# A change to a kernel

A Trainium2 kernel in raw Bass. Each change is traced through the code before it is run; then its result is given, and at the end why.

## The inputs

From the reference program:

~~~python
D_MODEL = 1024
BATCH = 1
SEQ = 2048
DEPTH = 1
HEAD_DIM = 64
ATTN_WIDTH = D_MODEL // 2
N_HEADS = ATTN_WIDTH // HEAD_DIM
N_KV_HEADS = 2
KV_GROUP = N_HEADS // N_KV_HEADS
KV_WIDTH = N_KV_HEADS * HEAD_DIM
WINDOW = 128
ATTN_BLOCK = 128
ROPE_THETA = 10000.0
NEG_INF = -1e30
LRU_WIDTH = D_MODEL - ATTN_WIDTH
LRU_BLOCKS = 8
LRU_BLOCK_DIM = LRU_WIDTH // LRU_BLOCKS
CONV_WIDTH = 4
LRU_C = 8.0
MIX_WIDTH = ATTN_WIDTH + LRU_WIDTH
IN_WIDTH = ATTN_WIDTH + 2 * KV_WIDTH + 2 * LRU_WIDTH
N_EXPERTS = 64
TOP_K = 8
N_GROUPS = 8
TOPK_GROUPS = 4
D_EXPERT = D_MODEL // 4
ROUTED_SCALE = 2.5
MOE_BLOCK = 128
ALPHA = (2.0 * DEPTH) ** 0.25
BETA = (8.0 * DEPTH) ** -0.25
NORM_EPS = 1e-5
kernel_name = "hymba_swa_rglru_moe_deepnorm"
_drawn_inputs = setup_inputs
def setup_inputs(seed: int = 0) -> dict:
    key = jax.random.key(seed)
    ks = jax.random.split(key, 32)
    L = DEPTH
    f32 = jnp.float32
    def nrm(k, shape, scale):
        return jax.random.normal(k, shape, f32) * scale
    u = jax.random.uniform(ks[8], (L, LRU_WIDTH), f32, minval=0.9, maxval=0.999)
    s = u ** (1.0 / LRU_C)
    lam = jnp.log(s) - jnp.log1p(-s)
    return {
        "x": nrm(ks[0], (BATCH, SEQ, D_MODEL), 1.0),
        "w_in": nrm(ks[1], (L, D_MODEL, IN_WIDTH), D_MODEL ** -0.5),
        "conv_w": nrm(ks[2], (L, CONV_WIDTH, LRU_WIDTH), CONV_WIDTH ** -0.5),
        "conv_b": nrm(ks[3], (L, LRU_WIDTH), 0.02),
        "w_rg": nrm(ks[4], (L, LRU_BLOCKS, LRU_BLOCK_DIM, LRU_BLOCK_DIM), LRU_BLOCK_DIM ** -0.5),
        "b_rg": nrm(ks[5], (L, LRU_WIDTH), 0.02),
        "w_ig": nrm(ks[6], (L, LRU_BLOCKS, LRU_BLOCK_DIM, LRU_BLOCK_DIM), LRU_BLOCK_DIM ** -0.5),
        "b_ig": nrm(ks[7], (L, LRU_WIDTH), 0.02),
        "lam": lam,
        "sinks": nrm(ks[9], (L, N_HEADS), 0.5),
        "g_attn": 1.0 + nrm(ks[10], (L, ATTN_WIDTH), 0.02),
        "g_lru": 1.0 + nrm(ks[11], (L, LRU_WIDTH), 0.02),
        "w_out": nrm(ks[12], (L, MIX_WIDTH, D_MODEL), MIX_WIDTH ** -0.5 * BETA),
        "ln1_g": 1.0 + nrm(ks[13], (L, D_MODEL), 0.02),
        "ln1_b": nrm(ks[14], (L, D_MODEL), 0.02),
        "w_router": nrm(ks[15], (L, D_MODEL, N_EXPERTS), D_MODEL ** -0.5),
        "e_bias": nrm(ks[16], (L, N_EXPERTS), 0.01),
        "w_gate": nrm(ks[17], (L, N_EXPERTS, D_MODEL, D_EXPERT), D_MODEL ** -0.5),
        "w_up": nrm(ks[18], (L, N_EXPERTS, D_MODEL, D_EXPERT), D_MODEL ** -0.5),
        "w_down": nrm(ks[19], (L, N_EXPERTS, D_EXPERT, D_MODEL), D_EXPERT ** -0.5 * BETA),
        "ws_gate": nrm(ks[20], (L, D_MODEL, D_EXPERT), D_MODEL ** -0.5),
        "ws_up": nrm(ks[21], (L, D_MODEL, D_EXPERT), D_MODEL ** -0.5),
        "ws_down": nrm(ks[22], (L, D_EXPERT, D_MODEL), D_EXPERT ** -0.5 * BETA),
        "ln2_g": 1.0 + nrm(ks[23], (L, D_MODEL), 0.02),
        "ln2_b": nrm(ks[24], (L, D_MODEL), 0.02),
    }
def setup_inputs(seed=0):
    import zlib
    import numpy as np
    out = dict(_drawn_inputs(seed))
    spreads = {}
    factors = {'b_rg': 4.924, 'b_ig': 4.215, 'sinks': 4.88, 'ln2_g': 2.912, 'ln2_b': 2.849}
    for name, (base, spread) in spreads.items():
        noise = np.random.default_rng([zlib.crc32(name.encode()), seed]).standard_normal(out[name].shape)
        drawn = base * np.exp(spread * noise) if base else spread * noise
        out[name] = __import__('jax').numpy.asarray(drawn.astype(out[name].dtype))
    for name, factor in factors.items():
        out[name] = (out[name] * factor).astype(out[name].dtype)
    return out
~~~

## The kernel

This version passes the check below. Parts that the changes do not touch are left out, as marked.

~~~python
from contextlib import ExitStack
import numpy as np
import concourse.bass as bass
from concourse import mybir
P = 128
D = 1024
SEQ = 2048
TILES = SEQ // P
KC = D // P
HD = 64
HEADS = 8
KVH = 2
ATT = 512
LRU = 512
LC = LRU // P
TAPS = 4
# ... lines 17 to 26 left out
FE = 256
# ... lines 28 to 32 left out
EPS = 1e-5
# ... lines 34 to 78 left out
def mixer(nc, x, w_in, conv_w, conv_b, w_rg, b_rg, w_ig, b_ig, lam, sinks, g_attn, g_lru,
# ... lines 80 to 83 left out
    with ExitStack() as ctx:
        def sb(name, shape, dt=F):
            return ctx.enter_context(nc.sbuf_tensor(name, shape, dt))
        def sem(name):
            spent.append(nc.alloc_semaphore(name=name))
            return spent[-1]
# ... lines 90 to 106 left out
        sp = sb("sp", [P, 8, LC])
# ... lines 108 to 118 left out
        S = sb("S", [P, HEADS, P])
# ... lines 120 to 360 left out
        def _(act):
            with nc.allow_non_contiguous_dma("small constants"):
                act.dma_start(lamc, lam[0].rearrange("(c p) -> p c", p=P)).then_inc(ident_lam_in, 16)
                act.dma_start(rows[0:TAPS * LC, :], conv_w[0].rearrange("k (c p) -> (k c) p", p=P)).then_inc(rows_in, 16)
                for i, v in ((0, conv_b), (1, b_rg), (2, b_ig), (4, g_lru)):
                    at = (TAPS + i) * LC
                    act.dma_start(rows[at:at + LC, :], v[0].rearrange("(c p) -> c p", p=P)).then_inc(rows_in, 16)
                at = (TAPS + 3) * LC
# ... lines 369 to 445 left out
            def previous(i, r):
# ... lines 447 to 449 left out
                nc.scalar.activation(heads_of[r], psS.tile[:, :, :, 0:P], ACT.Identity,
                                     bias=0.0 if i else first[:]).then_inc(prev_s, 1)
# ... lines 452 to 555 left out
        def _(dve):
            def low_x(t, g):
                u = T["x", t, g]
                dve.wait_ge(xhi_s, GROUP * g + t + 1)
                at = slice(t * P, (t + 1) * P)
# ... lines 561 to 665 left out
            def scores_max(i):
# ... lines 667 to 674 left out
                nc.vector.tensor_tensor(ds, nm, nsink[:], ALU.subtract).then_inc(ds_s, 1)
# ... lines 676 to 788 left out
            for c in range(WO_EARLY):
                dve.wait_ge(wohi_s, c + 1)
                nc.vector.tensor_tensor(wo_lo[:, c, :], wo_view(raw_gu)[:, c, :], wo_hi[:, c, :],
                                        ALU.subtract).then_inc(wolo_s, 1)
            sums(GROUPS - 1)
        @block.tensor
        def _(pe):
# ... lines 796 to 917 left out
            def halves(b, g):
# ... lines 919 to 969 left out
    def wait(self, eng, sem, behind=0, per=1, of=None):
# ... lines 971 to 996 left out
def loads_ahead(eng, steps, load, store, last_store=None):
# ... lines 998 to 1006 left out
def output_and_route(nc, passed, x, w_out, ln1_g, ln1_b, w_router, e_bias, ident, before_h, mixed, ssa, ssl,
                     htab, hT_d, mask, cum, raw_gu, raw_d, wo_hi, wo_lo, early, prefetch, row_out, hT_out, wt_out, acc, kept_out, spent, ahead, load_consts):
    wohi_s, wolo_s, mixed_in = early[1:]
    s_hi, s_lo, psG, psA, shared_in, hi_s, lo_s, first_in, gu_s = ahead
    HALF = KC // 2
    used_up = []
    routes = [(t, 2) for t in range(0, TILES, 2)]
    with ExitStack() as ctx:
# ... lines 1015 to 1018 left out
        def sem(name):
            used_up.append(nc.alloc_semaphore(name=name))
            return used_up[-1]
        wo = wo_view(raw_gu)
        wr = sb("wrouter", [P, KC, EXPERTS])
        before = sb("before", [P, EGROUPS, EGROUPS])
        gain = sb("gain1", [P, D])
        bias = sb("bias1", [P, D])
# ... lines 1027 to 1029 left out
        nhalf = sb("nhalf2", [P, 1])
# ... lines 1031 to 1039 left out
        mv = sb("mv", [P, 2])
        ve = sb("ve", [P, 1])
        rstd = sb("rstd", [P, 1])
# ... lines 1043 to 1070 left out
        stat_s = sem("stat_s")
        ve_s = sem("ve_s")
        rstd_s = sem("rstd_s")
        zg_s = sem("zg_s")
# ... lines 1075 to 1087 left out
        def _(sp):
# ... lines 1089 to 1096 left out
            def store_h(n):
                sp.wait_ge(h_s, n + 1)
                sp.dma_start(htab[n * P:(n + 1) * P, 0:D], h[n % 2][:]).then_inc(row_out[n % 2], 16)
# ... lines 1100 to 1115 left out
            with nc.allow_non_contiguous_dma("small constants"):
# ... lines 1117 to 1119 left out
                sp.dma_start(bias[:], bcast(ln1_b[0], 0, P)).then_inc(consts_in, 16)
# ... lines 1121 to 1143 left out
        def _(pool):
            nc.gpsimd.memset(eps[:], EPS).then_inc(consts_set, 1)
            nc.gpsimd.memset(nhalf[:], -0.5).then_inc(consts_set, 1)
# ... lines 1147 to 1149 left out
            for n in range(TILES):
                pool.wait_ge(stat_s, 3 * n + 3)
                if n:
                    pool.wait_ge(rstd_s, n)
                nc.gpsimd.tensor_scalar(ve[:], mv[:, 1:2], EPS, None, ALU.add).then_inc(ve_s, 1)
# ... lines 1155 to 1157 left out
                nc.gpsimd.tensor_tensor(rstd[:], ve[:], nhalf[:], ALU.pow).then_inc(rstd_s, 1)
            pool.wait_ge(fhi_s, 2)
            nc.gpsimd.tensor_tensor(mT_lo[1][:], mT[1][:], mT_hi[1][:], ALU.subtract).then_inc(flo_s, 1)
        @block.scalar
        def _(act):
            def high(n):
# ... lines 1164 to 1166 left out
                nc.scalar.activation(mT_hi[n % 2][:], mT[n % 2][:], ACT.Copy).then_inc(mhi_s, 1)
            def scale_x(n):
                act.wait_ge(xt_in[n % 2], 16 * (n // 2 + 1))
                nc.scalar.activation(xt[n % 2][:], xt[n % 2][:], ACT.Copy, scale=ALPHA).then_inc(xa_s, 1)
            def turned(n):
# ... lines 1172 to 1174 left out
                nc.scalar.activation(hT[n % 2][:], psT[:], ACT.Copy).then_inc(hT_s, 1)
            def keep(n):
# ... lines 1177 to 1179 left out
                nc.scalar.activation(kept[:], h[n % 2][:], ACT.Copy, scale=ALPHA).then_inc(kept_s, 1)
# ... lines 1181 to 1186 left out
            def split_high(c):
                if c == 0:
                    act.wait_ge(shared_in, 16 * 3)
                nc.scalar.activation(s_hi[:, 2 * c:2 * c + 2, :], raw_gu[:, 1, 2 * c:2 * c + 2, :], ACT.Copy).then_inc(hi_s, 1)
            def feature_high(n):
                act.wait_ge(first_in[n], 16)
                act.wait_ge(projL_s, TILES - 1 + n)
                nc.scalar.activation(mT_hi[n][:], mT[n][:], ACT.Copy).then_inc(fhi_s, 1)
            high(0)
            act.wait_ge(consts_set, 3)
            nc.scalar.activation(rms[:, 0, :], ssa, ACT.Sqrt, scale=1.0 / ATT, bias=eps[:]).then_inc(consts_set, 1)
            nc.scalar.activation(rms[:, 1, :], ssl, ACT.Sqrt, scale=1.0 / LRU, bias=eps[:]).then_inc(consts_set, 1)
# ... lines 1199 to 1213 left out
        def _(dve):
            done = [0]
            def link(ins):
                done[0] += 1
                ins.then_inc(chain_s, 1)
                dve.wait_ge(chain_s, done[0])
            def low(n):
                dve.wait_ge(mhi_s, n + 1)
                nc.vector.tensor_tensor(mT_lo[n % 2][:], mT[n % 2][:], mT_hi[n % 2][:], ALU.subtract).then_inc(mlo_s, 1)
# ... lines 1223 to 1234 left out
            def statistics(n):
                dve.wait_ge(z2_s, n + 1)
                for hf in range(2):
                    nc.vector.bn_stats(st[:, hf, :], z[:, hf * 512:(hf + 1) * 512]).then_inc(stat_s, 1)
                dve.wait_ge(stat_s, 3 * n + 2)
                if n:
                    dve.wait_ge(ve_s, n)
                nc.vector.bn_aggr(mv[:], st[:].rearrange("p a b -> p (a b)")).then_inc(stat_s, 1)
            def centre(n):
                dve.wait_ge(stat_s, 3 * n + 3)
                nc.vector.scalar_tensor_tensor(out=z[:], in0=z[:], scalar=mv[:, 0:1], in1=gain[:],
                                               op0=ALU.subtract, op1=ALU.mult).then_inc(zg_s, 1)
            def norm(n):
                dve.wait_ge(zg_s, n + 1)
# ... lines 1249 to 1304 left out
            def split_low(c):
                dve.wait_ge(hi_s, c + 1)
                nc.vector.tensor_tensor(s_lo[:, 2 * c:2 * c + 2, :], raw_gu[:, 1, 2 * c:2 * c + 2, :], s_hi[:, 2 * c:2 * c + 2, :],
                                        ALU.subtract).then_inc(lo_s, 1)
            def feature_low():
                dve.wait_ge(fhi_s, 1)
                nc.vector.tensor_tensor(mT_lo[0][:], mT[0][:], mT_hi[0][:], ALU.subtract).then_inc(flo_s, 1)
            for c in range(WO_EARLY, KC):
                dve.wait_ge(wohi_s, c + 1)
                nc.vector.tensor_tensor(wo_lo[:, c, :], wo[:, c, :], wo_hi[:, c, :], ALU.subtract).then_inc(wolo_s, 1)
# ... lines 1315 to 1425 left out
def place_and_share(nc, ident, consts, place_in, mask, cum, dpf, dbf, table, n_turns, idx, xg, gi, gi_s, x_in,
                    shared_in, raw_gu, raw_d, htab, hT_d, acc, prefetch_first, prefetch_second, row_out, hT_out, wt_out, kept_out, acc_out, spent, ahead, first_weights):
    s_hi, s_lo, psG, psO, _, _, _, _, gu_s = ahead
# ... lines 1429 to 1433 left out
    with ExitStack() as ctx:
# ... lines 1435 to 1438 left out
        def sem(name):
            return ctx.enter_context(nc.semaphore(name))
# ... lines 1441 to 1499 left out
        H_s = sem("H4_s")
# ... lines 1501 to 1504 left out
        out_s = sem("out4_s")
# ... lines 1506 to 1515 left out
        halves = (slice(0, KC // 2), slice(KC // 2, KC))
# ... lines 1517 to 1521 left out
        def _(sp):
# ... lines 1523 to 1527 left out
            def load_h(n):
                sp.wait_ge(row_out[n % 2], 16 * (n // 2 + 1))
                if n >= 2:
                    sp.wait_ge(out_s, n - 1)
                sp.dma_start(h[n % 2][:], htab[n * P:(n + 1) * P, 0:D]).then_inc(h_in[n % 2], 16)
            def store(n):
                sp.wait_ge(out_s, n + 1)
                sp.dma_start(acc[n * P:(n + 1) * P, :], out[n % 2][:]).then_inc(acc_out[n % 2], 16)
# ... lines 1536 to 1540 left out
            sp.dma_start(htab[SEQ:ROWS, 0:D], zeros[:]).then_inc(pads_out, 16)
            sp.dma_start(htab[SEQ:ROWS, D:ROW_W], zeros[:, 0:EXPERTS]).then_inc(pads_out, 16)
# ... lines 1543 to 1577 left out
        def _(act):
            nc.scalar.activation(cumb[:], cum[:], ACT.Copy).then_inc(cast_s, 1)
            def high(n):
# ... lines 1581 to 1583 left out
                nc.scalar.activation(hT_hi[n % 2][:], hT[n % 2][:], ACT.Copy).then_inc(hThi_s, 1)
            def silu(n):
                act.wait_ge(gu_s, n + 1)
                if n:
                    act.wait_ge(H_s, n)
                nc.scalar.activation(sg[:], psG[n % 2][:, 0:FE], ACT.Silu).then_inc(silu_s, 1)
            def high_HT(n):
# ... lines 1591 to 1593 left out
                nc.scalar.activation(HT_hi[:], psH[:, 0:FE].rearrange("p (a b) -> p a b", a=2), ACT.Copy).then_inc(HThi_s, 1)
            def places(n):
# ... lines 1596 to 1609 left out
                if compared(n):
                    nc.scalar.activation(OP[n % RING][:], away[n % 2][:], ACT.Relu, scale=token[:, n:n + 1]).then_inc(hotp_s, 1)
                else:
                    nc.scalar.activation(OP[n % RING][:], away[n % 2][:], ACT.Relu, scale=token[:, TILES + n:TILES + n + 1],
                                         bias=token[:, n:n + 1]).then_inc(hotp_s, 1)
# ... lines 1615 to 1618 left out
            for raw, hi, lo in d_pieces:
                nc.scalar.activation(hi, raw, ACT.Copy).then_inc(shared_hi_s, 1)
            for n in range(EARLY):
# ... lines 1622 to 1626 left out
                if n == EARLY - 2:
# ... lines 1628 to 1631 left out
                    for at in halves:
                        nc.scalar.activation(split[:, 0, at, :], raw_gu[:, 0, at, :], ACT.Copy).then_inc(guhi_s, 1)
# ... lines 1634 to 1640 left out
        def _(dve):
            done = [0]
            def link(ins):
                done[0] += 1
                ins.then_inc(seq, 1)
                dve.wait_ge(seq, done[0])
            def low(n):
                dve.wait_ge(hThi_s, n - DONE + 1)
                nc.vector.tensor_tensor(hT_lo[n % 2][:], hT[n % 2][:], hT_hi[n % 2][:], ALU.subtract).then_inc(hTlo_s, 1)
            def product(n):
# ... lines 1651 to 1653 left out
                nc.vector.tensor_tensor(H[n % 2][:], sg[:], psG[n % 2][:, FE:2 * FE], ALU.mult).then_inc(H_s, 1)
            def low_HT(n):
                dve.wait_ge(HThi_s, n + 1)
                nc.vector.tensor_tensor(HT_lo[:], psH[:, 0:FE].rearrange("p (a b) -> p a b", a=2), HT_hi[:],
                                        ALU.subtract).then_inc(HTlo_s, 1)
            def finish(n):
# ... lines 1660 to 1665 left out
                nc.vector.scalar_tensor_tensor(out=out[n % 2][:], in0=h[n % 2][:], scalar=ALPHA,
                                               in1=psY[:].rearrange("p a b -> p (a b)"),
                                               op0=ALU.mult, op1=ALU.add).then_inc(out_s, 1)
            def expert_starts():
# ... lines 1670 to 1675 left out
                link(nc.vector.tensor_tensor(bs[:], bend[:], nb[:], ALU.subtract))
# ... lines 1677 to 1723 left out
            def codes():
# ... lines 1725 to 1727 left out
                at = be[:, 0, :]
                for q, bit in ((1, RANK_BIT), (2, NEXT_BIT)):
                    link(nc.vector.scalar_tensor_tensor(out=be[:, 0, :], in0=be[:, q, :], scalar=float(1 << bit), in1=at,
                                                        op0=ALU.mult, op1=ALU.add))
                nc.vector.scalar_tensor_tensor(out=code[:], in0=be[:, 3, :], scalar=float(1 << FIRST_BIT), in1=at,
# ... lines 1733 to 1740 left out
            def split_low(pieces, first):
                for n, (raw, hi, lo) in enumerate(pieces):
                    dve.wait_ge(shared_hi_s, first + n + 1)
                    nc.vector.tensor_tensor(lo, raw, hi, ALU.subtract).then_inc(shared_lo_s, 1)
# ... lines 1745 to 1764 left out
            for n in range(EARLY):
# ... lines 1766 to 1774 left out
                if n == EARLY - 2:
                    indices()
                    dve.wait_ge(guhi_s, 1)
                    nc.vector.tensor_tensor(split[:, 1, halves[0], :], raw_gu[:, 0, halves[0], :], split[:, 0, halves[0], :],
                                            ALU.subtract).then_inc(gulo_s, 1)
# ... lines 1780 to 1792 left out
        def _(pe):
            pe.wait_ge(cast_s, 3)
            nc.tensor.matmul(psC[:, 0:EXPERTS], ones[:], cumb[:, TILES, :], start=True, stop=True).then_inc(count_s, 1)
            def row_ranks():
                pe.wait_ge(tri_s, 1)
                for hf in range(2):
                    t8 = slice(hf * 8, hf * 8 + 8)
# ... lines 1800 to 1802 left out
            def gate_up(n, parts):
                for part in parts:
                    left, right = ((hT_hi, s_hi), (hT_lo, s_hi), (hT_hi, s_lo))[part]
                    if part == 0:
                        pe.wait_ge(hThi_s, n - DONE + 1)
                        pe.wait_ge(H_s, n - 1)
                    elif part == 1:
                        pe.wait_ge(hTlo_s, n - DONE + 1)
                    for k in range(KC):
                        m = nc.tensor.matmul(psG[n % 2], left[n % 2][:, k, :], right[:, k, :],
# ... lines 1813 to 1815 left out
            def turn_H(n):
                pe.wait_ge(H_s, n + 1)
# ... lines 1818 to 1833 left out
            def down(n):
                if n:
                    pe.wait_ge(out_s, n)
# ... lines 1837 to 1840 left out
                for hf in range(2):
                    for part, (left, right) in enumerate(((HT_hi, 0), (HT_hi, 1), (HT_lo, 0))):
                        if part == 2 and hf == 0:
                            pe.wait_ge(HTlo_s, n + 1)
                        for c in range(2):
                            m = nc.tensor.matmul(psY[:, hf, :], left[:, c, :], s_d[:, right, c, hf * 512:(hf + 1) * 512],
# ... lines 1847 to 1872 left out
def experts(nc, passed, w_gate, w_up, w_down, ident, htab, acc, table, n_turns, idx, xg, gi, gi_s, x_in, acc_out, gu, guhi_s, gulo_s, wgu, wd, loaded, y, si, added,
            prefetch_shared, prefetch_hT):
    with ExitStack() as ctx:
# ... lines 1876 to 1879 left out
        def sem(name):
            return ctx.enter_context(nc.semaphore(name))
        HALF = KC // 2
        gu_hi, gu_lo = gu[:, :, 0], gu[:, :, 1]
        d_hi = sb("d_hi", [P, 2, FE // P, D], FR)
        d_lo = sb("d_lo", [P, 2, FE // P, D], FR)
# ... lines 1886 to 1892 left out
        psG = [ps(f"psG5_{i}", [P, 2 * FE]) for i in range(2)]
# ... lines 1894 to 1906 left out
        H_s = sem("H5_s")
# ... lines 1908 to 1937 left out
        def parts(raw, slot):
            def piece(t, at, k):
                return t[:, bass.ds(at, 1) if not isinstance(at, int) else slice(at, at + 1), k, :].rearrange("p a k n -> p (a k) n")
            for t, hi, lo, k in ((wgu, gu_hi, gu_lo, slice(0, HALF)), (wgu, gu_hi, gu_lo, slice(HALF, KC)),
                                 (wd, d_hi, d_lo, slice(0, FE // P))):
# ... lines 1943 to 1966 left out
        def _(sp):
# ... lines 1968 to 1981 left out
            for s, prefetch in enumerate((prefetch_shared, prefetch_hT)):
# ... lines 1983 to 2023 left out
        def _(act):
            def evac_x(nth, slot):
                for h in range(2):
                    act.wait_ge(turned[h], nth)
                    nc.scalar.activation(xT_hi[slot][:, h * HALF:(h + 1) * HALF, :], psX[h][:], ACT.Copy).then_inc(xhi_s[h], 1)
            def high(src, dst, done):
                carry_wait(act, passed)
                nc.scalar.activation(dst, src, ACT.Copy).then_inc(done, 1)
            block0, block1 = entries(act, 0, 2)
            act.wait_ge(down_in, 16)
            pieces = list(parts(0, 1))
            evac_x(1, 0)
            def split_gate_up(entry, before):
# ... lines 2037 to 2041 left out
                for src, hi, lo in list(parts(within(e & 1, 0, 1), 1 - entry.slot()))[0:2]:
                    high(src, hi, guhi_s)
            def split_down(entry, before):
# ... lines 2045 to 2048 left out
                for src, hi, lo in list(parts(within(e & 1, 0, 1), 1 - entry.slot()))[2:]:
                    high(src, hi, dhi_s)
            def silu(nth, slot, products):
                act.wait_ge(gu_s, nth)
                if products is not None:
                    act.wait_ge(H_s, products)
                nc.scalar.activation(sg[:], psG[slot][:, 0:FE], ACT.Silu).then_inc(silu_s, 1)
# ... lines 2056 to 2061 left out
            def body(i):
                nexts = entries(act, i * TURN + 1, TURN + 1)
                for n, s, k in steps(i):
                    s.wait(act, HTps_s)
                    nc.scalar.activation(HT_hi[:], psH[:, 0:FE].rearrange("p (a b) -> p a b", a=2), ACT.Copy).then_inc(HThi_s, 1)
# ... lines 2067 to 2071 left out
                    nc.scalar.activation(y[k][:, 0:512], psY[:, 0, :], ACT.Copy).then_inc(y_s[0], 1)
# ... lines 2073 to 2075 left out
        def _(dve):
            def evac_x(h, nth, slot):
                dve.wait_ge(xhi_s[h], nth)
                at = slice(h * HALF, (h + 1) * HALF)
                nc.vector.tensor_tensor(xT_lo[slot][:, at, :], psX[h][:], xT_hi[slot][:, at, :], ALU.subtract).then_inc(xlo_s[h], 1)
            def low(n, src, hi, dst):
                nc.vector.tensor_tensor(dst, src, hi, ALU.subtract).then_inc(dlo_s if n == 2 else gulo_s, 1)
            block0, block1 = entries(dve, 0, 2)
            pieces = list(parts(0, 1))
# ... lines 2085 to 2088 left out
            def split(entry, n):
                raw = within(entry.next() & 1, 0, 1)
                src, hi, lo = list(parts(raw, 1 - entry.slot()))[n]
# ... lines 2092 to 2097 left out
            def pair_weight(entry, slot, gathered):
                dve.wait_ge(x_in[slot], gathered * 16)
                carry_wait(dve, passed)
                nc.vector.tensor_copy(pairw[slot][:], xg[slot][:, bass.ds(entry.expert() + D, 1)]).then_inc(pairw_s, 1)
            def product(nth, slot):
# ... lines 2103 to 2106 left out
                nc.vector.scalar_tensor_tensor(out=H[slot][:], in0=psG[slot][:, FE:2 * FE], scalar=pairw[slot][:],
                                               in1=sg[:], op0=ALU.mult, op1=ALU.mult).then_inc(H_s, 1)
# ... lines 2109 to 2122 left out
            def body(i):
                nexts = entries(dve, i * TURN + 1, TURN + 1)
                for n, s, k in steps(i):
                    s.wait(dve, HThi_s)
                    nc.vector.tensor_tensor(HT_lo[:], psH[:, 0:FE].rearrange("p (a b) -> p a b", a=2), HT_hi[:],
                                            ALU.subtract).then_inc(HTlo_s, 1)
                    for h in range(2):
                        evac_x(h, s.n + 3, k)
                    s.wait(dve, H_s)
# ... lines 2132 to 2141 left out
        def _(pe):
# ... lines 2143 to 2146 left out
            def gate_up_high(nth, slot, entry):
# ... lines 2148 to 2150 left out
                if not isinstance(nth, int):
                    pe.wait_ge(H_s, nth - 2)
                w = entry.slot()
                carry_wait(pe, passed)
                for n, right in enumerate((gu_hi, gu_lo)):
                    for c in range(KC):
                        nc.tensor.matmul(psG[slot][:], xT_hi[slot][:, c, :],
                                         right[:, bass.ds(w, 1), c, :].rearrange("p a n -> p (a n)"),
                                         start=(n == 0 and c == 0), stop=False)
            def gate_up_low(nth, slot, entry):
# ... lines 2161 to 2164 left out
                for c in range(KC):
                    m = nc.tensor.matmul(psG[slot][:], xT_lo[slot][:, c, :],
# ... lines 2167 to 2183 left out
            pe.wait_ge(H_s, 1)
# ... lines 2185 to 2189 left out
            def body(i):
                words = entries(pe, i * TURN, TURN + 2)
                for n, s, k in steps(i):
# ... lines 2193 to 2200 left out
                    for h in range(2):
                        for part, (left, right) in enumerate(((HT_hi, d_hi), (HT_hi, d_lo), (HT_lo, d_hi))):
# ... lines 2203 to 2211 left out
                    pe.wait_ge(H_s, s.n + 2)
# ... lines 2213 to 2221 left out
            nc.tensor.matmul(psG[1][:], xT_hi[1][:, 0, :], gu_hi[:, 1, 0, :], start=False, stop=True)
# ... lines 2223 to 2226 left out
def share_and_norm(nc, passed, ident, ln2_g, ln2_b, hT_d, acc, out, raw_gu, raw_d, shared_in, hT_in, n_turns, added):
    LATE = TILES - EARLY
    with ExitStack() as ctx:
# ... lines 2230 to 2233 left out
        def sem(name):
            return ctx.enter_context(nc.semaphore(name))
        s_gu = sb("s_gu6", [P, 2, KC, 2 * FE], FR)
        s_d = sb("s_d6", [P, 2, FE // P, D], FR)
# ... lines 2238 to 2244 left out
        gain = sb("gain6", [P, D])
        bias = sb("bias6", [P, D])
        nhalf = sb("nhalf6", [P, 1])
        z = sb("z6", [P, TILES, D])
        junk = sb("junk6", [P, D])
        st = sb("st6", [P, 2, 6])
        mv = sb("mv6", [P, TILES, 2])
        total = sb("total6", [P, TILES])
        nmean = sb("nmean6", [P, TILES])
        square = sb("square6", [P, TILES])
        ve = sb("ve6", [P, TILES])
        rstd = sb("rstd6", [P, TILES])
        nmr = sb("nmr6", [P, TILES])
        psG = [ps(f"psG6_{i}", [P, 2 * FE]) for i in range(2)]
        psH = ps("psH6", [P, 512])
        psY = ps("psY6", [P, 2, 512])
        gain_ps = ps("gain6_ps", [P, D])
        gain_in = sem("gain6_in")
        bias_in = sem("bias6_in")
# ... lines 2264 to 2273 left out
        H_s = sem("H6_s")
        HTps_s = sem("HTps6_s")
        HThi_s = sem("HThi6_s")
        HTlo_s = sem("HTlo6_s")
        y_s = sem("y6_s")
        sum_s = sem("sum6_s")
        stat_s = sem("stat6_s")
        total_s = sem("total6_s")
        nmean_s = sem("nmean6_s")
        square_s = sem("square6_s")
# ... lines 2284 to 2300 stand in the diff
                eng.wait_ge(z_in[t], 16)
            else:
                eng.wait_ge(sum_s, t - EARLY + 1)
        def whole_ready(eng, n):
            if n < 3:
                eng.wait_ge(other_hi_s, n + 1)
            else:
                eng.wait_ge(shared_hi_s, n - 2)
        @block.sync
        def _(sp):
            def load_z(t):
                sp.dma_start(z[:, t, :], acc[t * P:(t + 1) * P, :]).then_inc(z_in[t], 16)
            def load_hT(n):
                sp.wait_ge(hTlo_s, n - EARLY - HT_AHEAD + 1)
                sp.dma_start(hT[(n - EARLY) % HT_AHEAD], hT_d[n]).then_inc(hT_in[(n - EARLY) % HT_AHEAD], 16)
# ... lines 2316 to 2324 stand in the diff
                carry_wait(sp, passed)
            for g in range(LATE):
                for t in (2 * g, 2 * g + 1):
                    if t < EARLY:
                        load_z(t)
# ... lines 2330 to 2339 stand in the diff
                pool.dma_start(gain[:], bcast(ln2_g[0], 0, P)).then_inc(gain_in, 16)
                pool.dma_start(bias[:], bcast(ln2_b[0], 0, P)).then_inc(bias_in, 16)
            nc.gpsimd.memset(nhalf[:], -0.5).then_inc(nhalf_s, 1)
            pool.wait_ge(nhalf_s, 1)
            done = [0]
            def link(ins):
                done[0] += 1
                ins.then_inc(small_s, 1)
                pool.wait_ge(small_s, done[0])
            def at(t):
                return slice(t, t + 1)
            def factors(t):
                link(nc.gpsimd.tensor_tensor(rstd[:, at(t)], ve[:, at(t)], nhalf[:], ALU.pow))
                nc.gpsimd.tensor_tensor(nmr[:, at(t)], nmean[:, at(t)], rstd[:, at(t)], ALU.mult).then_inc(factor_s, 1)
            def own_factors(t):
                pool.wait_ge(stat_s, 3 * own.index(t) + 3)
                nc.gpsimd.tensor_scalar(nmean[:, at(t)], mv[:, t, 0:1], -1.0, None, ALU.mult)
                link(nc.gpsimd.tensor_scalar(ve[:, at(t)], mv[:, t, 1:2], EPS, None, ALU.add))
                factors(t)
            def mean(t):
                pool.wait_ge(total_s, other.index(t) + 1)
                nc.gpsimd.tensor_scalar(nmean[:, at(t)], total[:, at(t)], -1.0 / D, None, ALU.mult).then_inc(nmean_s, 1)
            def other_factors(t):
                pool.wait_ge(square_s, other.index(t) + 1)
# ... lines 2364 to 2387 stand in the diff
            def high(n):
                j = n - EARLY
                act.wait_ge(hT_in[j % HT_AHEAD], 16 * (j // HT_AHEAD + 1))
                if j >= 2:
                    act.wait_ge(gu_s, j - 1)
                nc.scalar.activation(hT_hi[n % 2][:], hT[j % HT_AHEAD], ACT.Copy).then_inc(hThi_s, 1)
            def silu(n):
                j = n - EARLY
                act.wait_ge(gu_s, j + 1)
                if j:
                    act.wait_ge(H_s, j)
                nc.scalar.activation(sg[:], psG[n % 2][:, 0:FE], ACT.Silu).then_inc(silu_s, 1)
            def high_HT(n):
# ... lines 2401 to 2404 left out
                nc.scalar.activation(HT_hi[:], psH[:, 0:FE].rearrange("p (a b) -> p a b", a=2), ACT.Copy).then_inc(HThi_s, 1)
            def add_up(t):
                z_ready(act, t)
                if t > 1:
                    act.wait_ge(square_s, other.index(t))
                nc.scalar.activation(junk[:], z[:, t, :], ACT.Copy, accum_out=total[:, t:t + 1]).then_inc(total_s, 1)
            def squares(t):
                act.wait_ge(nmean_s, other.index(t) + 1)
                act.wait_ge(total_s, other.index(t) + 1)
                nc.scalar.activation(junk[:], z[:, t, :], ACT.Square, bias=nmean[:, t:t + 1],
                                     accum_out=square[:, t:t + 1]).then_inc(square_s, 1)
            def normalise(t):
                act.wait_ge(factor_s, t + 1)
                nc.scalar.activation(z[:, t, :], z[:, t, :], ACT.Identity, scale=rstd[:, t:t + 1],
                                     bias=nmr[:, t:t + 1]).then_inc(zn_s, 1)
# ... lines 2420 to 2422 left out
            for raw, hi, lo in gu_pieces[3:]:
                nc.scalar.activation(hi, raw, ACT.Copy).then_inc(shared_hi_s, 1)
            for raw, hi, lo in d_pieces:
                nc.scalar.activation(hi, raw, ACT.Copy).then_inc(shared_hi_s, 1)
            act.wait_ge(gain_in, 16)
            nc.scalar.activation(gain_ps[:], gain[:], ACT.Copy).then_inc(gain_s, 1)
            silu(EARLY)
            high(EARLY + 2)
            for g in range(LATE):
                n = EARLY + g
                if n + 1 < TILES:
                    silu(n + 1)
                    high_HT(n)
                if n + 3 < TILES:
                    high(n + 3)
                if g < LATE - 1:
                    add_up(2 * g + 1)
                    if n + 2 == TILES:
                        high_HT(n + 1)
                    squares(2 * g + 1)
# ... lines 2443 to 2448 stand in the diff
                for n, (raw, hi, lo) in enumerate(pieces):
                    whole_ready(dve, first + n)
                    nc.vector.tensor_tensor(lo, raw, hi, ALU.subtract).then_inc(shared_lo_s, 1)
            def low(n):
                j = n - EARLY
                dve.wait_ge(hThi_s, j + 1)
                nc.vector.tensor_tensor(hT_lo[n % 2][:], hT[j % HT_AHEAD], hT_hi[n % 2][:], ALU.subtract).then_inc(hTlo_s, 1)
            def product(n):
                j = n - EARLY
                dve.wait_ge(silu_s, j + 1)
                if j >= 2:
                    dve.wait_ge(HTps_s, j - 1)
                nc.vector.tensor_tensor(H[n % 2][:], sg[:], psG[n % 2][:, FE:2 * FE], ALU.mult).then_inc(H_s, 1)
            def low_HT(n):
                dve.wait_ge(HThi_s, n - EARLY + 1)
                nc.vector.tensor_tensor(HT_lo[:], psH[:, 0:FE].rearrange("p (a b) -> p a b", a=2), HT_hi[:],
                                        ALU.subtract).then_inc(HTlo_s, 1)
# ... lines 2466 to 2469 left out
            def stats(t):
                k = own.index(t)
                z_ready(dve, t)
                if k:
                    dve.wait_ge(stat_s, 3 * k)
                for h in range(2):
                    nc.vector.bn_stats(st[:, h, :], z[:, t, h * 512:(h + 1) * 512]).then_inc(stat_s, 1)
                dve.wait_ge(stat_s, 3 * k + 2)
                nc.vector.bn_aggr(mv[:, t, :], st[:].rearrange("p a b -> p (a b)")).then_inc(stat_s, 1)
            def times_gain(t):
# ... lines 2480 to 2496 stand in the diff
            low(EARLY)
            low(EARLY + 1)
            split_low(gu_pieces, 0)
            split_low(d_pieces, len(gu_pieces))
            product(EARLY)
            low(EARLY + 2)
            for g in range(LATE):
                n = EARLY + g
                if n + 1 < TILES:
                    low_HT(n)
                    product(n + 1)
                if n + 3 < TILES:
                    low(n + 3)
# ... lines 2510 to 2516 stand in the diff
                    times_gain(2 * g - 1) if g else None
                    add_shared(n)
                elif n + 1 < TILES:
                    add_shared(n)
                    low_HT(n + 1)
# ... lines 2522 to 2527 stand in the diff
        def _(pe):
            def gate_up(n, parts):
                j = n - EARLY
                for part in parts:
                    left, right = ((hT_hi, 0), (hT_lo, 0), (hT_hi, 1))[part]
                    if part == 0:
                        pe.wait_ge(hThi_s, j + 1)
                        if j >= 2:
                            pe.wait_ge(H_s, j - 1)
                    elif part == 1:
                        pe.wait_ge(hTlo_s, j + 1)
                    for k in range(KC):
# ... lines 2540 to 2544 left out
                        m = nc.tensor.matmul(psG[n % 2][:], left[n % 2][:, k, :], s_gu[:, right, k, :],
# ... lines 2546 to 2548 left out
            def turn_H(n):
                j = n - EARLY
                pe.wait_ge(H_s, j + 1)
# ... lines 2552 to 2556 left out
            def down(n):
# ... lines 2558 to 2563 left out
                for hf in range(2):
                    for part, (left, right) in enumerate(((HT_hi, 0), (HT_hi, 1), (HT_lo, 0))):
                        if part == 2 and hf == 0:
                            pe.wait_ge(HTlo_s, j + 1)
                        for c in range(2):
                            m = nc.tensor.matmul(psY[:, hf, :], left[:, c, :], s_d[:, right, c, hf * 512:(hf + 1) * 512],
# ... lines 2570 to 2581 left out
def decoder_layer(nc, x, w_in, conv_w, conv_b, w_rg, b_rg, w_ig, b_ig, lam, sinks, g_attn, g_lru, w_out,
# ... lines 2583 to 2588 left out
    acc = nc.dram_tensor("acc", [ROWS, D], F).ap()
    with ExitStack() as ctx:
# ... lines 2591 to 2612 left out
        raw_d = sb("raw_d", [P, W_SLOTS, FE // P, D])
# ... lines 2614 to 2617 left out
        wo_hi, wo_lo = (out_weights.enter_context(nc.sbuf_tensor(n, [P, KC, D], FR, side="right")) for n in ("wo_hi", "wo_lo"))
# ... lines 2619 to 2622 left out
        shared_in = ctx.enter_context(nc.semaphore("shared_in"))
# ... lines 2624 to 2631 left out
        first_in = [ctx.enter_context(nc.semaphore(f"first_in{i}")) for i in range(2)]
# ... lines 2633 to 2648 left out
        with ExitStack() as routing:
# ... lines 2650 to 2656 left out
            s_hi = routing.enter_context(nc.sbuf_tensor("s_hi", [P, KC, 2 * FE], FR))
            psG0 = routing.enter_context(nc.psum_tensor("psG0", [P, 2 * FE], F))
            psO = routing.enter_context(nc.psum_tensor("psO", [P, 2, 512], F))
# ... lines 2660 to 2692 left out
        y = [sb(f"y5_{i}", [P, D]) for i in range(2)]
# ... lines 2694 to 2722 left out
_OUTS = [((1, SEQ, D), "float32")]
def kernel(**inputs):
# ... lines 2725 to 2731 left out
    for name in _INS + list(consts):
# ... lines 2733 to 2735 left out
    for i, (shape, dtype) in enumerate(_OUTS):
# ... lines 2737 to 2742 left out
~~~

## The check

Each version is built for the chip and then run in the instruction-level simulator with its race detector on. The run must end, and the outputs must be finite and agree with the reference within bounds. A version can fail by a data race, a semaphore race, a deadlock, NaN or inf, wrong values, a read of memory that it has not written, or a refusal by the build. The simulator fills memory that was never written with NaN and refuses most reads of bytes that still belong to an earlier tile.

## Change 1, to the kernel above

~~~diff
--- before.py
+++ after.py
@@ -2284,17 +2284,21 @@
         small_s = sem("small6_s")
         factor_s = sem("factor6_s")
         last_s = sem("last6_s")
+        own_mean_s = sem("own_mean6_s")
         zn_s = sem("zn6_s")
         zg_s = sem("zg6_s")
         pool_o = sem("pool6_o")
         dve_o = sem("dve6_o")
+        bias_s = sem("bias6_s")
+        half_s = sem("half6_s")
         out_s = sem("out6_s")
         gu_pieces = [(raw_gu[:, 0, 2 * c:2 * c + 2, :], s_gu[:, 0, 2 * c:2 * c + 2, :], s_gu[:, 1, 2 * c:2 * c + 2, :]) for c in range(KC // 2)]
         d_pieces = [(raw_d[:, 0, c, :], s_d[:, 0, c, :], s_d[:, 1, c, :]) for c in range(FE // P)]
         PIECES = len(gu_pieces) + len(d_pieces)
-        own = list(range(0, TILES, 2)) + [TILES - 1]
-        other = list(range(1, TILES - 1, 2))
+        own = list(range(0, TILES, 2))
+        other = list(range(1, TILES, 2))
         pooled = TILES - 2
+        halves = [slice(0, 512), slice(512, D)]
         block = ctx.enter_context(nc.Block())
         def z_ready(eng, t):
             if t < EARLY:
@@ -2316,9 +2320,15 @@
             def store(t):
                 if t < pooled:
                     sp.wait_ge(pool_o, t + 1)
+                    if t == pooled - 1:
+                        sp.wait_ge(half_s, 1)
                 else:
-                    sp.wait_ge(dve_o, t - pooled + 1)
+                    sp.wait_ge(dve_o, 2 * (t - pooled) + 2)
                 sp.dma_start(out[0, t * P:(t + 1) * P, :], z[:, t, :]).then_inc(out_s, 16)
+            def store_last(t):
+                for hf, at in enumerate(halves):
+                    sp.wait_ge(dve_o, 2 * (t - pooled) + hf + 1)
+                    sp.dma_start(out[0, t * P:(t + 1) * P, at], z[:, t, at]).then_inc(out_s, 16)
             nt = sp.value_load(n_turns[0:1, 0:1], min_val=0, max_val=BLOCKS // TURN)
             for k in range(2):
                 sp.wait_ge(added[k], nt * (16 * TURN // 2))
@@ -2330,10 +2340,10 @@
                 load_z(EARLY + g)
                 if 2 <= g < 2 + LATE - HT_AHEAD:
                     load_hT(EARLY + g - 2 + HT_AHEAD)
-            for g in range(LATE):
-                store(2 * g)
-                store(2 * g + 1)
-            sp.wait_ge(out_s, 16 * TILES)
+            for t in range(TILES - 1):
+                store(t)
+            store_last(TILES - 1)
+            sp.wait_ge(out_s, 16 * (TILES + 1))
         @block.gpsimd
         def _(pool):
             with nc.allow_non_contiguous_dma("small constants"):
@@ -2364,24 +2374,31 @@
                 pool.wait_ge(nmean_s, other.index(t) + 1)
                 link(nc.gpsimd.tensor_scalar(ve[:, at(t)], square[:, at(t)], 1.0 / D, EPS, ALU.mult, ALU.add))
                 factors(t)
-            def last_factor(t):
+            def last_own_factor(t):
                 pool.wait_ge(stat_s, 3 * own.index(t) + 3)
+                nc.gpsimd.tensor_scalar(nmean[:, at(t)], mv[:, t, 0:1], -1.0, None, ALU.mult).then_inc(own_mean_s, 1)
                 link(nc.gpsimd.tensor_scalar(ve[:, at(t)], mv[:, t, 1:2], EPS, None, ALU.add))
+                nc.gpsimd.tensor_tensor(rstd[:, at(t)], ve[:, at(t)], nhalf[:], ALU.pow).then_inc(last_s, 1)
+            def last_other_factor(t):
+                pool.wait_ge(square_s, other.index(t) + 1)
+                link(nc.gpsimd.tensor_scalar(ve[:, at(t)], square[:, at(t)], 1.0 / D, EPS, ALU.mult, ALU.add))
                 nc.gpsimd.tensor_tensor(rstd[:, at(t)], ve[:, at(t)], nhalf[:], ALU.pow).then_inc(last_s, 1)
             def add_bias(t):
                 pool.wait_ge(zg_s, t + 1)
                 pool.wait_ge(bias_in, 16)
-                nc.gpsimd.tensor_tensor(z[:, t, :], z[:, t, :], bias[:], ALU.add).then_inc(pool_o, 1)
+                part = halves[0] if t == pooled - 1 else slice(0, D)
+                nc.gpsimd.tensor_tensor(z[:, t, part], z[:, t, part], bias[:, part], ALU.add).then_inc(pool_o, 1)
             for g in range(LATE):
                 if g < LATE - 1:
                     mean(2 * g + 1)
                     own_factors(2 * g)
                     other_factors(2 * g + 1)
                 else:
-                    last_factor(TILES - 2)
-                    last_factor(TILES - 1)
+                    last_other_factor(TILES - 1)
                 if g:
                     add_bias(2 * g - 2)
+                    if g == LATE - 2:
+                        last_own_factor(TILES - 2)
                     add_bias(2 * g - 1)
         @block.scalar
         def _(act):
@@ -2443,6 +2460,14 @@
                 if g < LATE - 1:
                     normalise(2 * g)
                     normalise(2 * g + 1)
+            act.wait_ge(bias_in, 16)
+            act.wait_ge(H_s, LATE)
+            for hf, at in enumerate(halves):
+                nc.scalar.activation(psG[hf][:], bias[:, at], ACT.Copy).then_inc(bias_s, 1)
+            add_up(TILES - 1)
+            act.wait_ge(total_s, LATE)
+            nc.scalar.activation(nmean[:, TILES - 1:TILES], total[:, TILES - 1:TILES], ACT.Copy, scale=-1.0 / D).then_inc(nmean_s, 1)
+            squares(TILES - 1)
         @block.vector
         def _(dve):
             def split_low(pieces, first):
@@ -2480,17 +2505,24 @@
                 dve.wait_ge(gain_s, 1)
                 dve.wait_ge(zn_s, t + 1)
                 nc.vector.tensor_tensor(z[:, t, :], z[:, t, :], gain_ps[:], ALU.mult).then_inc(zg_s, 1)
+            def bias_half(t):
+                dve.wait_ge(zg_s, t + 1)
+                dve.wait_ge(bias_s, 2)
+                nc.vector.tensor_tensor(z[:, t, halves[1]], z[:, t, halves[1]], psG[1][:], ALU.add).then_inc(half_s, 1)
             def norm_last(t):
-                k = own.index(t)
                 dve.wait_ge(gain_s, 1)
-                dve.wait_ge(stat_s, 3 * k + 3)
+                if t == pooled:
+                    dve.wait_ge(own_mean_s, 1)
+                else:
+                    dve.wait_ge(nmean_s, LATE)
+                nc.vector.scalar_tensor_tensor(out=z[:, t, :], in0=z[:, t, :], scalar=nmean[:, t:t + 1], in1=gain_ps[:],
+                                               op0=ALU.add, op1=ALU.mult).then_inc(zg_s, 1)
                 dve.wait_ge(last_s, t - pooled + 1)
-                nc.vector.scalar_tensor_tensor(out=z[:, t, :], in0=z[:, t, :], scalar=mv[:, t, 0:1], in1=gain_ps[:],
-                                               op0=ALU.subtract, op1=ALU.mult).then_inc(zg_s, 1)
                 dve.wait_ge(zg_s, t + 1)
-                dve.wait_ge(bias_in, 16)
-                nc.vector.scalar_tensor_tensor(out=z[:, t, :], in0=z[:, t, :], scalar=rstd[:, t:t + 1], in1=bias[:],
-                                               op0=ALU.mult, op1=ALU.add).then_inc(dve_o, 1)
+                dve.wait_ge(bias_s, 2)
+                for hf, at in enumerate(halves):
+                    nc.vector.scalar_tensor_tensor(out=z[:, t, at], in0=z[:, t, at], scalar=rstd[:, t:t + 1], in1=psG[hf][:],
+                                                   op0=ALU.mult, op1=ALU.add).then_inc(dve_o, 1)
             dve.wait_ge(shared_in, 16 * 6)
             for raw, hi, lo in gu_pieces[0:3]:
                 nc.vector.tensor_copy(hi, raw).then_inc(other_hi_s, 1)
@@ -2510,7 +2542,6 @@
                 stats(2 * g)
                 if n + 1 == TILES:
                     add_shared(n)
-                    stats(TILES - 1)
                 if g:
                     times_gain(2 * g - 2)
                 if n + 2 < TILES:
@@ -2522,6 +2553,7 @@
                     times_gain(2 * g - 1)
                 else:
                     times_gain(2 * g - 1)
+            bias_half(pooled - 1)
             norm_last(TILES - 2)
             norm_last(TILES - 1)
         @block.tensor
~~~

### Trace

1. The diff in order.
- Semaphores `own_mean_s`, `bias_s`, `half_s` are added. `own` drops tile 15, `other` gains it, and `halves` names two 512-column slices.
- SP: `store` waits on `half_s` for tile 13 and on an even `dve_o` count for tile 14. `store_last` writes tile 15 in two halves. The final count becomes `16 * (TILES + 1)`.
- Pool: `last_own_factor` and `last_other_factor` replace `last_factor`. `add_bias(13)` covers only columns 0 to 511.
- ACT: a tail copies `bias` into `psG[0]` and `psG[1]`, sums tile 15, writes `nmean` column 15, and squares tile 15.
- DVE: `bias_half` is new. `norm_last` takes `nmean` as its scalar and `psG` as bias, with two outputs per tile. `stats(TILES - 1)` goes.

2. Constants. TILES = 16. The old stores `2 * g`, `2 * g + 1` over `range(LATE)` had to cover 16 tiles, so LATE = 8, EARLY = 8, `pooled` = 14. `own` is 0, 2, ..., 14 (index of 14 is 7). `other` is 1, 3, ..., 15 (index of 15 is 7).

3. Stores. Tiles 0 to 12 wait for `pool_o` t + 1. Tile 13 waits for `pool_o` 14 and `half_s` 1. Tile 14 waits for `dve_o` 2, tile 15 for 3 and then 4. `norm_last` increments `dve_o` twice per tile, on one queue in order: 2, then 4. There are 15 + 2 = 17 stores, and 16 * 17 is the final wait. The counts agree.

4. Could Pool deadlock at `last_own_factor(14)`? It runs at g = 6, between `add_bias(10)` and `add_bias(11)`, and waits for `stat_s` 3 * 7 + 3 = 24. DVE produces that in `stats(14)` at g = 7, before `times_gain(12)`. Pool has already issued the factors of 12 and 13, and printed DVE lines take no wait on `pool_o`. ACT's `normalise(12)` and `normalise(13)` need those factors only. At g = 7 Pool waits for `square_s` 8, which comes from the ACT tail. That tail needs `H_s` 8 and `sum_s` 8, neither of which depends on Pool's last factor. No cycle appears in the printed lines.

5. The PSUM reuse. ACT waits for `H_s` LATE = 8 before writing `psG`. Product 15 raises `H_s` to 8; it reads `psG[1]`, and product 14 read `psG[0]` before it. The silu of tile 15 and all gate-up matmuls precede that product through `silu_s` and `gu_s`. Each `psG` is 512 fp32, one bank. DVE reads the copies after `bias_s` 2, and ACT touches neither bank later. The reads are ordered with the writes.

6. Operands. `norm_last` has SBUF `z` as in0 and PSUM `gain_ps` or `psG` as in1, which keeps to the Trainium skill's PSUM rule of at most one tensor input from PSUM for VectorE. Scalars are `[P, 1]` SBUF columns. ACT may write PSUM in fp32. The `bias` copy waits for `bias_in` 16. These are legal.

7. Tile 13 in two parts. Pool writes columns 0 to 511 after `zg_s` 14, DVE writes 512 to 1023 after `zg_s` 14 and `bias_s` 2. The column ranges are disjoint and both follow `times_gain(13)`.

8. Is `nmean_s` a semaphore race, now that two engines increment it? Pool raises it to 7 through `mean(13)`. ACT passed `squares(13)`, which waits for 7, before its tail. The eighth increment is ACT's alone, so a wait for 8 means column 15 is written. That also closes `nmean` for `norm_last(15)`.

9. The ACT tail on tile 15. `add_up(15)` waits for `sum_s` 8 and `square_s` 7, writes `junk` and `total`, and raises `total_s` to 8. ACT waits for that 8, writes `nmean` and raises `nmean_s` to 8. Then `squares(15)` waits for `nmean_s` 8 and `total_s` 8 and reads `z[:, 15, :]` with `bias=nmean[:, t:t + 1]`, raising `square_s` to 8 on completion. The `junk` reuse is closed by `total_s` 8.

10. Who else touches `z[:, 15, :]` then? DVE's `norm_last(15)` takes the `else` branch, `dve.wait_ge(nmean_s, LATE)`, and at once issues `scalar_tensor_tensor(out=z[:, t, :], in0=z[:, t, :], scalar=nmean[:, t:t + 1], ...)`. It writes in place. The same value 8 that admits this write also admits ACT's read in `squares(15)`. Is there another DVE wait that implies `square_s` 8?

11. DVE's waits before that write, one by one. `bias_half(13)`: `zg_s` 14 and `bias_s` 2, both raised before `add_up(15)`. `norm_last(14)`: `gain_s`, `own_mean_s` 1, `last_s` 14 - 14 + 1 = 1, `zg_s` 15, `bias_s` 2. The first `last_s` increment comes from `last_own_factor(14)`, issued at g = 6, ahead of `last_other_factor(15)`; it says nothing about `square_s` 8. `norm_last(15)`: `gain_s`, `nmean_s` 8, then the write. Its wait for `last_s` 2, which does follow `square_s` 8 through Pool, stands after the write.

12. The old code put `dve.wait_ge(last_s, ...)` before the first write of z; the diff moves it below. For tile 14 this does no harm: the statistics were DVE's own `bn_stats`, and `own_mean_s` follows `stat_s` 24, so the reads are over. For tile 15 the variance reader is now ACT, and the overview page of the Trainium skill says engines run in parallel and are ordered only through semaphores. ACT reading `z[:, 15, :]` and DVE writing all 1024 columns of it are unordered. The two tend to start together, because both are released by the same increment if DVE is already waiting. If DVE is late, the conflict is still unordered for the race detector.

13. Consequences besides the race: a square taken of partly rewritten values would spoil `rstd` for tile 15. The values stay finite in all likelihood, but the unordered pair is met first. No deadlock, semaphore fault or unwritten read competes with it.

14. Forecast: the counts and PSUM reuse hold, while the early in-place centring of tile 15 has no wait covering ACT's `squares(15)`. The missing order exists on every schedule, so a data race on `z[:, 15, :]` is expected.

Verdict before the run: it fails with a data race (chance of passing: 4 in 100).

### Result

The version failed with a data race.

~~~text
RaceCondition: Single-core race (core 0)
WRITE(z6) without proper synchronization with prior op READ(z6) which is Activation instruction #1580, but this WRITE is only synchronized with Activation instructions through #1579.
Prior Instruction I-10845 : ACT Activation wait:S[total6_s]>=8 out=[dt.float32@junk6_set:[[1024, 128], [1, 1024]], dt.float32@square6_set+15:[[16, 128], [1, 1]]] in=[dt.float32@z6_set+15360:[[16384, 128], [1, 1024]], dt.float32@nmean6_set+15:[[16, 128], [1, 1]], 1, 0] func=ActivationFunctionType.Square  update:S[square6_s]++1
Current Instruction I-11044 : DVE TensorScalarPtr wait:S[nmean6_s]>=8 out=[dt.float32@z6_set+15360:[[16384, 128], [1, 1024]]] in=[dt.float32@z6_set+15360:[[16384, 128], [1, 1024]], dt.float32@nmean6_set+15:[[16, 128], [1, 1]], dt.float32@gain6_ps_set:[[1024, 128], [1, 1024]]] op0=AluOpType.add reverse0=False op1=AluOpType.mult reverse1=False apply_transpose=False is_tensor_scalar_addr=False is_scalar_tensor_tensor=True is_tensor_tensor_scan=False negate_second_output=False  update:S[zg6_s]++1
~~~

## Trying a fix

Steps 10 to 12 found this fault: ACT #1580, released by `total6_s` 8, is `squares(15)`; DVE I-11044, released by `nmean6_s` 8, is the in-place centring at column 15360. The repair must order that write after `square_s` 8, without delaying tile 14.

~~~diff
--- before.py
+++ after.py
@@ -2516,4 +2516,5 @@
                 else:
                     dve.wait_ge(nmean_s, LATE)
+                    dve.wait_ge(square_s, LATE)
                 nc.vector.scalar_tensor_tensor(out=z[:, t, :], in0=z[:, t, :], scalar=nmean[:, t:t + 1], in1=gain_ps[:],
                                                op0=ALU.add, op1=ALU.mult).then_inc(zg_s, 1)
~~~

`square_s` reaches 8 when `squares(15)` completes, so the centring follows the last ACT read of `z[:, 15, :]`. The ACT tail needs `sum_s` 8 and `H_s` 8, both raised by DVE before `norm_last`, so the added wait closes no cycle. All increments of `square_s` come from ACT in order. What remains is a fault behind the race, such as wrong values or an ordering in left-out lines; none shows in the printed ones. Chance of passing: 92 in 100.

The patched version passed the check.

The run confirms that `dve.wait_ge(square_s, LATE)` orders the centring of tile 15 after `squares(15)`; the patched version was not run on a chip. The patch cures the fault and keeps the whole change. It gives up only the overlap of that centring with the square, which was the race. The wait stands in the `else` branch, so tile 14 takes none, and the centring can still precede `last_s` 2. The statement in the try that DVE raises `sum_s` before `norm_last` rests on the body of `add_shared`, which is left out; the run that passed shows that the added wait closes no cycle.

## Why change 1 failed

Rule, from the message and the code: a write, in place or not, must be ordered by waits, directly or through other engines, after every earlier read of the same bytes by another engine. A wait for the mean shows that the mean is written and says nothing of a read issued after it.

The old `norm_last` waited for `stat_s` and `last_s` before its first write, and tile 15's statistics were DVE's own.

A chip would be exposed too: the overview page of the Trainium skill calls unsynced concurrent access to the same memory a real hazard. Squares of values already multiplied by the gain would give a wrong `rstd` for tile 15. How often this happens was not run.

The trace in hindsight. The forecast of a data race on `z[:, 15, :]` was right. Steps 9 to 12 decided it: step 9 placed the square after the `nmean_s` increment, step 10 matched it with the DVE write, step 11 found no other wait implying `square_s` 8, and step 12 named the moved `last_s` wait.

One clause of step 11 is false: `zg_s` 14 need not be raised before `add_up(15)`. At g = 7 DVE issues `times_gain(13)`, which raises it, after `add_shared(15)`, and `add_up(15)` is admitted by `sum_s` 8, which likely comes from that `add_shared(15)`, whose body is left out. Of the two waits in `bias_half(13)`, only `bias_s` 2 is sure to be met first. The conclusion of step 11 stands, since `zg_s` 14 comes from DVE itself and does not wait for `squares(15)`.

Step 2 derived LATE = 8 from the old store loop; the wait for `nmean6_s` in the message agrees. Step 4 rested on printed lines only, with parts of the DVE and PE bodies left out. The patched version, which adds one wait and passes, settles for the simulator the doubts over `last_own_factor`, the `psG` reuse, the two producers of `nmean_s` and the split tile 13.

To carry over. When a tile's statistics move to another engine and its in-place update is admitted by an early result such as the mean, check that a wait before that write also covers the other engine's last read of the tile.
